# A change to a kernel

A Trainium2 kernel in raw Bass. Each change is traced through the code before it is run; then its result is given, and at the end why.

## The inputs

From the reference program:

~~~python
D_MODEL = 1024
BATCH = 1
SEQ = 256
DEPTH = 1
MEM_LEN = 256
EPS = 1e-6
NEG_INF = -1e30
BIG = 1e30
GLA_HEADS = 4
GLA_DK = 64
GLA_DV = 128
GLA_RANK = 16
GLA_TAU = 16.0
GLA_CHUNK = 64
NSA_HEADS = 8
NSA_KV_GROUPS = 2
NSA_HPG = NSA_HEADS // NSA_KV_GROUPS
NSA_DH = 64
CMP_BLOCK = 32
CMP_STRIDE = 16
CMP_HIDDEN = 128
SLC_BLOCK = 64
SLC_TOPK = 16
WINDOW = 512
Q_BLOCK = 128
REL_BUCKETS = 32
REL_MAX_DIST = 2048
XA_HEADS = 4
XA_DH = D_MODEL // XA_HEADS
PEER_HEADS = 8
PEER_NKEYS = 128
PEER_EXPERTS = PEER_NKEYS * PEER_NKEYS
PEER_TOPK = 16
PEER_DKEY = 128
PEER_TOKEN_CHUNK = 128
IN_SIZES = (GLA_HEADS * GLA_DK, GLA_HEADS * GLA_DK, GLA_HEADS * GLA_DV, GLA_HEADS * GLA_DV, GLA_RANK,
            NSA_HEADS * NSA_DH,
            NSA_KV_GROUPS * NSA_DH, NSA_KV_GROUPS * NSA_DH,
            NSA_KV_GROUPS * NSA_DH, NSA_KV_GROUPS * NSA_DH,
            NSA_KV_GROUPS * NSA_DH, NSA_KV_GROUPS * NSA_DH,
            NSA_HEADS * 3)
IN_COLS = sum(IN_SIZES)
def setup_inputs(seed=0):
    out = dict(first_inputs(seed))
    for name, value in second_inputs(seed + 1).items():
        if name != "x":
            out[name + "_2"] = value
    return out
def setup_inputs(seed=0):
    import zlib
    import numpy as np
    out = dict(_drawn_inputs(seed))
    spreads = {}
    factors = {'cmp_pos_k': 3.948,
     'norm_xattn': 5.137,
     'norm_mem': 4.408,
     'norm_mix_g_2': 4.223,
     'hgrn_lb_logits_2': 7.907,
     'hgrn_norm_g_2': 21.767,
     'hyena_conv_b_2': 27.736,
     'filt_b1_2': 7.199,
     'filt_freq1_2': 8.0,
     'filt_b2_2': 5.998,
     'filt_freq2_2': 27.942,
     'filt_decay_2': 4.368,
     'norm_ffn_g_2': 31.128,
     'norm_final_g_2': 22.975,
     'norm_ffn': 4.978}
    for name, (base, spread) in spreads.items():
        noise = np.random.default_rng([zlib.crc32(name.encode()), seed]).standard_normal(out[name].shape)
        drawn = base * np.exp(spread * noise) if base else spread * noise
        out[name] = jnp.asarray(drawn.astype(out[name].dtype))
    for name, factor in factors.items():
        out[name] = (out[name] * factor).astype(out[name].dtype)
    return out
~~~

## The kernel

This version passes the check below. Parts that the changes do not touch are left out, as marked.

~~~python
import itertools
from contextlib import ExitStack
from typing import NamedTuple
import concourse.bass as bass
from concourse import mybir
import numpy as np
T, D, P = 256, 1024, 128
NT, KD = T // P, D // P
EPS = 1e-6
NEG_INF = -1e30
GLA_H, GLA_DK, GLA_RANK = 4, 64, 16
GLA_TAU = 16.0
# ... lines 13 to 18 left out
PEER_H, NKEYS, TOPK = 8, 128, 16
HG_H = 8
# ... lines 21 to 24 left out
GROUP = 4
# ... lines 26 to 58 left out
    c["reset"] = np.tile((np.arange(T) % P != 0).astype(f), (P, 1))
# ... lines 60 to 79 left out
    def once(self):
        self.counter.sent += self.counter.by
        assert self.counter.sent == self.value, (self.counter.name, self.counter.sent, self.value)
        return self.counter.handle, self.counter.by
class Signal:
    def __init__(self, name, handle, by=1):
        self.name, self.handle, self.by, self.counted, self.sent = name, handle, by, 0, 0
    def next(self):
        self.counted += self.by
        return Mark(self, self.counted)
class Seq:
    def __init__(self, e):
        self.e, self.passed = e, {}
# ... lines 93 to 98 left out
    phases = 1
# ... lines 100 to 103 left out
    def scalar(self, q):
        pass
    def vector(self, q):
        pass
    def pool(self, q):
        pass
# ... lines 110 to 136 left out
def together(main, filler, every):
    for n, _ in enumerate(main):
        if n % every == 0:
            next(filler, None)
class Parts:
    def __init__(self, high, low, whole=None):
        self.high, self.low, self.marks, self.free = high, low, [None] * KD, None
        self.whole, self.whole_free = whole, None
# ... lines 145 to 149 left out
        self.nc, self.ctx, self.dram = nc, ctx, dram
# ... lines 151 to 161 left out
        self.whole = False
# ... lines 163 to 169 left out
    def mark(self, name):
        return self.sig(name).next()
    def sb(self, name, shape, ctx=None, dtype=F32):
        return (ctx or self.ctx).enter_context(self.nc.sbuf_tensor(name, shape, dtype))
    def bank(self, b, n=1):
        return self.psum[:, 512 * b:512 * (b + n)]
    def plan(self, step):
        self.steps.append(step)
        return step
# ... lines 179 to 181 left out
    def load(self, out, src, after=()):
# ... lines 183 to 200 left out
    def channels(self, src, acts, evac):
        self.submit(src, lambda unit: self.plan(Channels(self, unit, acts, evac)))
    def tokens(self, srcs, acts, cols, evac):
        whole = Tokens(self, acts, cols, srcs.shape[0], evac)
# ... lines 205 to 211 left out
    def __init__(self, c, out, src, after=()):
        slot = c.n_small % len(c.small_before)
        self.out, self.src, self.after = out, src, tuple(after) + tuple(c.fence) + (c.small_before[slot],)
# ... lines 215 to 227 left out
        self.unit.whole, self.unit.slot, self.unit.ready = self.ring, slot, c.landed[slot].next()
# ... lines 229 to 237 left out
        u.part, u.whole = part, None
# ... lines 239 to 243 left out
        u.ready = c.mark("weights_low_by_" + self.low_by)
# ... lines 245 to 248 left out
    def scalar(self, q):
        q.wait_ge(self.landed, self.part_free)
        q.e.activation(self.high, self.ring, ACT.Copy).then_inc(*self.rounded.once())
# ... lines 252 to 280 left out
        self.marks = list(acts.marks)
        self.done = c.mark("multiplied")
# ... lines 283 to 301 left out
    def scalar(self, q):
        self.evac.scalar(q, self.out, self.done)
    def vector(self, q):
        self.evac.vector(q, self.out, self.done)
    def pool(self, q):
        self.evac.pool(q, self.out, self.done)
class LateChannels(Channels):
    phases = 2
# ... lines 310 to 312 left out
    def scalar(self, q):
        yield
        self.evac.scalar(q, self.out, self.done)
    def vector(self, q):
        yield
        self.evac.vector(q, self.out, self.done)
    def pool(self, q):
        yield
        self.evac.pool(q, self.out, self.done)
def late_channels(c, srcs, acts, evac, make_norm, beside=()):
# ... lines 323 to 337 left out
    def __init__(self, c, acts, cols, n_units, evac):
        self.acts, self.cols, self.n_units, self.n_k, self.evac = acts, cols, n_units, KD // n_units, evac
class TokenUnit(Step):
    def __init__(self, c, whole, unit, n):
        self.whole, self.unit, self.n = whole, unit, n
# ... lines 343 to 346 left out
        self.marks = list(whole.acts.marks)
        self.done = c.mark("multiplied")
# ... lines 349 to 361 left out
        whole, w, acts = self.whole, self.weights, self.whole.acts
# ... lines 363 to 377 left out
    def scalar(self, q):
        if self.final:
            for i in range(NT):
                self.evacs[i].scalar(q, self.whole.out[i], self.done)
class Evac:
    def scalar(self, q, out, done):
        pass
    def vector(self, q, out, done):
        pass
    def pool(self, q, out, done):
        pass
class Keep(Evac):
    def __init__(self, dst, func=ACT.Copy, scale=1.0, after=()):
        self.dst, self.func, self.scale, self.after = dst, func, scale, after
    def out_of_psum(self, c):
        self.kept = c.mark("kept")
        c.last_kept = self.kept
        return self.kept
    def scalar(self, q, out, done):
        q.wait_ge(done, *self.after)
        q.e.activation(self.dst, out, self.func, bias=0.0, scale=self.scale).then_inc(*self.kept.once())
class Late(Evac):
    def __init__(self, dst, scale, c):
        self.dst, self.scale, self.c = dst, scale, c
    def out_of_psum(self, c):
        self.scaled = c.last_kept = c.mark("late_scaled")
        return self.scaled
    def vector(self, q, out, done):
        q.wait_ge(done)
        q.e.scalar_tensor_tensor(out=self.dst, in0=out, scalar=self.scale, in1=self.c.rms, op0=ALU.mult,
                                 op1=ALU.mult).then_inc(*self.scaled.once())
class AddToH(Evac):
    def __init__(self, c, h, n, squares):
        self.h, self.n, self.c, self.squares = h[:, n, :], n, c, squares
    def out_of_psum(self, c):
# ... lines 413 to 415 left out
    def vector(self, q, out, done):
        q.wait_ge(done)
        q.e.tensor_tensor(self.h, self.h, out, ALU.add).then_inc(*self.added.once())
    def pool(self, q, out, done):
        self.square.pool(q)
class Square(Step):
    def __init__(self, c, squares, k, x, after):
        self.out, self.x, self.after = squares.work[:, k, :], x, after
        self.extra = squares.free
        self.squared = squares.marks[k] = c.mark("squared")
    def pool(self, q):
        q.wait_ge(*self.after, *self.extra)
        q.e.tensor_tensor(self.out, self.x, self.x, ALU.mult).then_inc(*self.squared.once())
class Squares:
    def __init__(self, work, free=()):
        self.work, self.marks, self.free = work, [None] * KD, tuple(free)
# ... lines 432 to 440 left out
        last = q.e.matmul(self.out, self.ones, self.squares, start=self.k == 0, stop=self.k == KD - 1)
# ... lines 442 to 446 left out
        self.mean, self.root, self.ready = c.mark("mean_square"), c.mark("root"), c.mark("rstd")
# ... lines 448 to 455 left out
    def scalar(self, q):
        q.wait_ge(self.mean)
        q.e.activation(self.tmp, self.tmp, ACT.Sqrt).then_inc(*self.root.once())
class SquareGained(Step):
    def __init__(self, c, out, k, x, gain, after):
        self.out, self.x, self.gain, self.after = out[:, k, :], x, gain[:, k:k + 1], tuple(after)
        self.squared = c.mark("head_squared")
    def scalar(self, q):
        q.wait_ge(*self.after)
        q.e.activation(self.out, self.x, ACT.Square, bias=0.0, scale=self.gain).then_inc(*self.squared.once())
# ... lines 466 to 474 left out
        last = q.e.matmul(self.out, self.ones, self.squares, start=self.k == 0, stop=self.k == KD - 1)
# ... lines 476 to 479 left out
        self.c, self.tmp, self.both = c, tmp, both
        self.summed = [c.summed, c.summed_gained]
        self.mean, self.root, self.ready = c.mark("mean_square"), c.mark("root"), c.mark("rstd")
# ... lines 483 to 500 left out
    def __init__(self, c, x, gain, tmp, k):
        self.x, self.gain, self.tmp = x[:, k, :], gain[:, k:k + 1], tmp
    def vector(self, q):
        q.e.scalar_tensor_tensor(out=self.x, in0=self.x, scalar=self.gain, in1=self.tmp, op0=ALU.mult, op1=ALU.mult)
class NormalizeChunk(Step):
    def __init__(self, c, x, gain, out, tmp, parts, k):
        self.x, self.gain, self.out, self.tmp = x[:, k, :], gain[:, k:k + 1], out[:, k, :], tmp
        self.high, self.low, self.parts_free = parts.high[:, k, :], parts.low[:, k, :], parts.free
        self.normed, self.rounded, self.ready = c.mark("normed"), c.mark("acts_high"), c.mark("acts_low")
        parts.marks[k] = self.ready
# ... lines 511 to 515 left out
    def scalar(self, q):
        q.wait_ge(self.parts_free, self.normed)
        q.e.activation(self.high, self.out, ACT.Copy).then_inc(*self.rounded.once())
class GainedActs(Step):
    def __init__(self, c, x, gain, parts, k, after=()):
        self.x, self.gain, self.high, self.low = x, gain[:, k:k + 1], parts.high[:, k, :], parts.low[:, k, :]
        self.after, self.parts_free = tuple(after), parts.free
        self.rounded, self.ready = c.mark("acts_high"), c.mark("acts_low")
        parts.marks[k] = self.ready
    def scalar(self, q):
        q.wait_ge(self.parts_free, *self.after)
        q.e.activation(self.high, self.x, ACT.Identity, bias=0.0, scale=self.gain).then_inc(*self.rounded.once())
# ... lines 528 to 532 left out
    def __init__(self, c, x, gain, out, tmp, parts=None, after=()):
        self.x, self.gain, self.out, self.tmp, self.parts, self.after = x, gain, out, tmp, parts, tuple(after)
# ... lines 535 to 568 left out
    def __init__(self, c, x, parts, k, after=()):
        self.x, self.high, self.low, self.after = x, parts.high[:, k, :], parts.low[:, k, :], tuple(after)
        self.parts_free = parts.free
        self.rounded, self.ready = c.mark("acts_high"), c.mark("acts_low")
        parts.marks[k] = self.ready
    def scalar(self, q):
        q.wait_ge(self.parts_free, *self.after)
        q.e.activation(self.high, self.x, ACT.Copy).then_inc(*self.rounded.once())
    def vector(self, q):
        q.wait_ge(self.rounded)
        q.e.tensor_tensor(self.low, self.x, self.high.bitcast(F32), ALU.subtract).then_inc(*self.ready.once())
class Barrier(Step):
    def __init__(self, c):
        self.drained = {role: c.mark(role + "_drained") for role in ("tensor", "scalar", "vector", "pool")}
        c.fence = tuple(self.drained.values())
# ... lines 584 to 586 left out
    def scalar(self, q):
        q.e.drain().then_inc(*self.drained["scalar"].once())
        q.wait_ge(*self.drained.values())
    def vector(self, q):
        q.e.drain().then_inc(*self.drained["vector"].once())
        q.wait_ge(*self.drained.values())
    def pool(self, q):
        q.e.drain().then_inc(*self.drained["pool"].once())
        q.wait_ge(*self.drained.values())
def settle(c, q, role, ins):
    m = c.mark(role + "_settled")
    ins.then_inc(*m.once())
    q.wait_ge(m)
# ... lines 600 to 604 left out
    def __init__(self, c, xn, xr):
        self.xn, self.xr, self.marks = xn, xr, list(xn.marks)
        self.turned = xr.marks = [c.mark("reversed") for _ in range(KD)]
# ... lines 608 to 612 left out
class GateInputs(Step):
    phases = 3
    def __init__(self, c, whole, normed, small_w, small_came, glr, gates, w2, w2_came, gate):
        self.c, self.whole, self.small_w, self.glr, self.gates = c, whole, small_w, glr, gates
# ... lines 617 to 627 left out
        c, whole = self.c, self.whole
# ... lines 629 to 662 left out
    def __init__(self, c, gate, za, z_kept):
        self.c, self.gate, self.za, self.z_kept = c, gate, za, z_kept
        self.logged, self.ready = c.mark("gla_gate_log"), c.mark("gla_gate_ready")
# ... lines 666 to 676 left out
    def __init__(self, c, at, b, gate, ready):
        self.c, self.at, self.b, self.gate, self.ready, self.reset = c, at, b, gate, ready, c.reset[:, :]
        self.cleared, self.scanned = c.mark("gla_scores_cleared"), c.mark("gla_scanned")
    def pool(self, q):
        q.e.memset(self.at, 0.0).then_inc(*self.cleared.once())
# ... lines 682 to 686 left out
class GlaLevel(Step):
# ... lines 688 to 690 left out
        self.phases = 5 if m else 2
# ... lines 692 to 700 left out
    def vector(self, q):
        c, g, m = self.c, self.g, self.m
        if m:
            eu = g.e[:, self.u, :, :]
            bb, ee = halves(g.b[:, :, :], m), halves(eu, m)
# ... lines 706 to 757 left out
class HeadNorm(Step):
    phases = 5
    def __init__(self, c, o, hd, b, sq, tmp, tmp_free, gain, gated, ready):
        self.c, self.b, self.gain, self.ready = c, b, gain, tuple(ready)
# ... lines 762 to 781 left out
    def vector(self, q):
# ... lines 783 to 785 left out
        q.e.tensor_scalar(self.tmp, self.c.bank(self.b)[:, 0:T], 1.0 / P, EPS, ALU.mult, ALU.add).then_inc(
# ... lines 787 to 795 left out
class GlaHead(Step):
    phases = 6
# ... lines 798 to 800 left out
        self.mixed, self.taken = c.mark("gla_mixed"), c.mark("gla_taken")
# ... lines 802 to 805 left out
    def tensor(self, q):
# ... lines 807 to 811 left out
        q.e.matmul(c.bank(u)[:, P:T], vh[:, 1, :], g.at[:, r, j, 1, :], start=False, stop=True).then_inc(
# ... lines 813 to 820 left out
    def vector(self, q):
        yield
        yield from self.norm.vector(q)
class Gla:
    pass
def gla(c, ctx, q, k, gate, gate_ready, projected, v, values, gr, out_gain, o, finish_gates):
    g = Gla()
    g.q, g.k, g.v, g.projected, g.values = q, k, v, projected, values
# ... lines 829 to 832 left out
    g.at = c.sb("gla_scores", [P, 2, 2, NT, P], ctx)
    g.across = c.sb("gla_scores_across", [P, 2, 2, P], ctx)
    start = c.plan(GlaStart(c, g.at[:, :, :, :, :], g.b, gate, gate_ready))
    g.cleared, g.scanned = start.cleared, start.scanned
    g.operands_free, g.kept = [(), ()], None
    yield from pipeline(c, [lambda u, n=n, m=m: GlaLevel(c, g, n, m, u) for n, m in enumerate([P] + LEVELS + [0])], 2)
# ... lines 839 to 841 left out
    gated_ready = finish_gates()
    yield from pipeline(c, [lambda u, h=h: GlaHead(c, g, h, u, sq, tmp, tmp_free, out_gain, gr, o, gated_ready)
                            for h in range(GLA_H)], GLA_H)
class SwapGroups(Step):
    def __init__(self, c, kv, projected):
        self.c, self.kv, self.after = c, kv, list(projected)
# ... lines 848 to 858 left out
        self.after = [swap.swapped, pos_came] + list(swap.after)
        self.ready = c.mark("cmp_blocks")
# ... lines 861 to 874 left out
        self.c, self.raw, self.n, self.last, self.blocks, self.col = c, raw, n, n == n_units - 1, blocks, col
        self.ready, self.b, self.bank_free = ready, b, bank_free
# ... lines 877 to 892 left out
        self.ready = c.mark("cmp_hidden")
# ... lines 894 to 898 left out
def compress(c, s, kv, projected):
    srcs = [c.dram["cmp_k_w1"], c.dram["cmp_v_w1"]]
    after = list(projected) + [s.swap_came]
# ... lines 902 to 917 left out
    keys = c.plan(CompressedKeys(c, s.w2, s.w2_came, s.hid[:, 0, :, :], s.hid[:, 1, :, :], [hidden], s.k_cmp[:, :],
# ... lines 919 to 941 left out
class CompressedKeys(Step):
# ... lines 943 to 950 left out
    def tensor(self, q):
# ... lines 952 to 956 left out
        last.then_inc(*self.keys.once())
# ... lines 958 to 964 left out
    def vector(self, q):
        c, early = self.c, P // CMP_STRIDE - 1
        q.wait_ge(self.keys)
# ... lines 968 to 971 left out
class BranchGates(Step):
    def __init__(self, c, sig, gates, gates_kept, cmp_coef):
        self.c, self.sig, self.gates, self.gates_kept, self.cmp_coef = c, sig, gates, gates_kept, cmp_coef
        self.sigmoid, self.ready = c.mark("nsa_gate_sigmoid"), c.mark("nsa_gate_ready")
    def scalar(self, q):
        q.wait_ge(self.gates_kept)
        q.e.activation(self.sig[:, :, :], self.gates, ACT.Sigmoid).then_inc(*self.sigmoid.once())
# ... lines 979 to 983 left out
class Attend(Step):
    phases = 6
# ... lines 986 to 1007 left out
    def tensor(self, q):
        c, s, i, n, b0 = self.c, self.s, self.i, self.n, self.b0
        q_i = slice(P * i, P * i + P)
        q.wait_ge(*s.projected, *self.bank_free)
# ... lines 1012 to 1018 left out
        else:
            rows = slice(64 * self.g, 64 * self.g + 64)
            keys = s.kv[("ks", "kw")[self.branch]]
# ... lines 1022 to 1040 left out
    def vector(self, q):
# ... lines 1042 to 1066 left out
        q.wait_ge(s.gates_ready)
# ... lines 1068 to 1096 left out
class NsaOutputs(Step):
    phases = 5
# ... lines 1099 to 1158 left out
def nsa(c, ctx, s, q, kv, vt, o, projected, values, room):
# ... lines 1160 to 1168 left out
    first, second = chains
# ... lines 1170 to 1174 left out
def first_mixer(c, h, xn, work, tmp, mem_kv, spare):
    with ExitStack() as ctx:
# ... lines 1177 to 1193 left out
        gates = c.sb("nsa_gates", [P, NT, 24], ctx)
# ... lines 1195 to 1197 left out
        with ExitStack() as inner:
# ... lines 1199 to 1218 left out
            projected = [c.last_kept]
# ... lines 1220 to 1268 left out
        filler = projections()
# ... lines 1270 to 1315 left out
class AttendMemory(Step):
    phases = 6
# ... lines 1318 to 1329 left out
    def tensor(self, q):
        c, x, b = self.c, self.x, self.b
        tile = slice(P * self.i, P * self.i + P)
        q.wait_ge(*x.projected, *self.bank_free)
# ... lines 1334 to 1389 left out
    def scalar(self, q):
        self.split.scalar(q)
    def vector(self, q):
        self.split.vector(q)
# ... lines 1394 to 1421 left out
class Route(Step):
    phases = 3
# ... lines 1424 to 1460 left out
    def scalar(self, q):
# ... lines 1462 to 1472 left out
        q.e.activation(self.gates, self.gates, ACT.Exp).then_inc(*self.powers.once())
# ... lines 1474 to 1489 left out
    def vector(self, q):
        c, r = self.c, self.r
        heads = range(PEER_H)
# ... lines 1493 to 1513 left out
        q.e.tensor_tensor(self.gates, r.top, over(r.top[:, :, 0], TOPK, 2), ALU.subtract).then_inc(
# ... lines 1515 to 1519 left out
        q.e.tensor_tensor(self.res[:, 2, :, :], self.gates, over(self.zs, TOPK, 2), ALU.mult).then_inc(
# ... lines 1521 to 1528 left out
class Routing:
    def __init__(self, c, area, half_dim, q, sk, queries, pairs, gates_high, gates_low):
        self.half_dim, self.q, self.sk, self.queries, self.pairs = half_dim, q, sk, list(queries), pairs
        self.gates_high, self.gates_low = gates_high, gates_low
        at = [0]
# ... lines 1534 to 1558 left out
class Onehots(Step):
    phases = 2
# ... lines 1561 to 1598 left out
class ApplyGates(Step):
    def __init__(self, c, x, g, spread):
        self.c, self.x, self.g, self.spread, self.there = c, x, g, spread.spread, x.there
        gates = c.bank(spread.b, 2).rearrange("p (t a n) -> p a n t", t=GROUP, a=2)
# ... lines 1603 to 1611 left out
    def scalar(self, q):
        q.wait_ge(self.spread, self.copy_free)
        q.e.activation(self.copy, self.high, ACT.Copy).then_inc(*self.copied.once())
    def vector(self, q):
        there, copy = self.there, self.copy
        tokens = slice(GROUP * self.g, GROUP * self.g + GROUP)
        dst, kept = self.x.experts[:, 0:there, tokens], self.x.experts[:, there:NKEYS, tokens]
        q.wait_ge(self.copied)
        q.e.tensor_tensor(self.high[:, 0:there, :], copy[:, 0:there, :], self.low[:, 0:there, :],
                          ALU.add).then_inc(*self.added.once())
        q.e.tensor_tensor(kept, copy[:, there:NKEYS, :], self.low[:, there:NKEYS, :],
                          ALU.add).then_inc(*self.stored.once())
        q.wait_ge(self.added)
        q.e.tensor_tensor(dst, dst, self.high[:, 0:there, :], ALU.mult).then_inc(*self.applied.once())
class Hidden(Evac):
    def __init__(self, x, n, after):
        self.x, self.n, self.after = x, n, after
    def out_of_psum(self, c):
# ... lines 1630 to 1645 left out
    def vector(self, q, out, done):
        if self.gated:
            dst = self.x.experts[:, self.n, 0:self.gated]
            q.wait_ge(self.kept, self.stored)
            q.e.tensor_tensor(dst, out[:, 0:self.gated], dst, ALU.mult).then_inc(*self.multiplied.once())
# ... lines 1651 to 1656 left out
    def scalar(self, q):
        q.wait_ge(*self.gated, *self.coef_free)
        q.e.activation(self.high, self.src, ACT.Copy).then_inc(*self.rounded.once())
    def vector(self, q):
        q.wait_ge(self.rounded)
        q.e.tensor_tensor(self.low, self.src, self.high.bitcast(F32), ALU.subtract).then_inc(*self.ready.once())
# ... lines 1663 to 1706 left out
    def vector(self, q):
        self.evac.vector(q, self.c.bank(self.b)[:, 0:T], self.turned)
    def pool(self, q):
        self.evac.pool(q, None, None)
class Experts:
    pass
def peer(c, h, xn, work, tmp, gained, squares, name, gain, half_dim, wq, subkeys, down, up, following=()):
    n_q = 2 * PEER_H * half_dim // P
    with ExitStack() as ctx:
# ... lines 1716 to 1742 left out
        with ExitStack() as inner:
# ... lines 1744 to 1746 left out
            n_groups, used, finished, first = T // GROUP, 0, 0, 43
# ... lines 1748 to 1802 left out
class LowerBound(Step):
    def __init__(self, c, lbl, lb, one_minus, t2):
        self.c, self.lbl, self.lb, self.one_minus, self.t2 = c, lbl, lb, one_minus, t2
        self.shifted, self.powers, self.ready = c.mark("hg_lb_shifted"), c.mark("hg_lb_powers"), c.mark("hg_lb_ready")
    def vector(self, q):
        c, lb, one_minus, t2 = self.c, self.lb, self.one_minus, self.t2
        settle(c, q, "vector", q.e.tensor_tensor(lb, self.lbl[:, 0, :], self.lbl[:, 1, :], ALU.max))
        q.e.tensor_tensor(t2, self.lbl, over(lb, 2, 1), ALU.subtract).then_inc(*self.shifted.once())
        q.wait_ge(self.powers)
        settle(c, q, "vector", q.e.tensor_tensor(one_minus, t2[:, 0, :], t2[:, 1, :], ALU.add))
        settle(c, q, "vector", q.e.reciprocal(one_minus, one_minus))
        settle(c, q, "vector", q.e.tensor_tensor(lb, t2[:, 0, :], one_minus, ALU.mult))
        q.e.tensor_scalar(one_minus, lb, -1.0, 1.0, ALU.mult, ALU.add).then_inc(*self.ready.once())
# ... lines 1816 to 1854 stand in the diff
        self.at, self.after, self.cleared = at, after, c.mark("hg_scores_cleared")
    def pool(self, q):
        q.wait_ge(self.after)
        q.e.memset(self.at, 0.0).then_inc(*self.cleared.once())
class HgrnLevel(Step):
# ... lines 1860 to 1875 left out
    def vector(self, q):
        c, s, m = self.c, self.s, self.m
        if m:
# ... lines 1879 to 1881 left out
            q.wait_ge(s.scanned, *self.operands_free)
# ... lines 1883 to 1893 left out
            q.wait_ge(self.q_decayed, *s.projected)
# ... lines 1895 to 1901 left out
        else:
            q.wait_ge(*self.operands_free)
            q.e.tensor_tensor(self.kl[:, :, :], s.kf[:, :, :], s.kb[:, :, :], ALU.add).then_inc(
                *self.k_scaled.once())
            yield
        for part in range(2):
            yield
            heads = slice(4 * part, 4 * part + 4)
            b0 = 2 * self.u
            area = c.bank(b0, 2).rearrange("p (h i t) -> p h i t", h=4, i=NT)
            q.wait_ge(self.scored[part], s.cleared, self.kept_before[part])
# ... lines 1913 to 1927 left out
    def tensor(self, q):
# ... lines 1929 to 1935 left out
        else:
            yield
            q.wait_ge(*self.s.projected)
# ... lines 1939 to 1949 left out
class HgrnHead(Step):
# ... lines 1951 to 1957 left out
    def tensor(self, q):
        s, hd, out = self.s, self.hd, self.c.bank(self.b)
        v0, v1 = self.v[:, 0, P * hd:P * hd + P], self.v[:, 1, P * hd:P * hd + P]
        q.wait_ge(*self.after, *self.bank_free)
        q.e.matmul(out[:, 0:P], v0, s.at[:, hd, 0, :], start=True, stop=False)
        q.e.matmul(out[:, 0:P], v1, s.bwd[:, hd, :], start=False, stop=True)
        q.e.matmul(out[:, P:T], v0, s.fwd[:, hd, :], start=True, stop=False)
        q.e.matmul(out[:, P:T], v1, s.at[:, hd, 1, :], start=False, stop=True).then_inc(*self.mixed.once())
    def scalar(self, q):
        q.wait_ge(self.mixed, self.o_free)
# ... lines 1968 to 1997 stand in the diff
    for hd in range(HG_H):
        c.hg_taken = c.plan(HgrnHead(c, s, hd, v, o, o_free)).taken
        yield
class Activate(Step):
    def __init__(self, c, x, func, after):
        self.x, self.func, self.after, self.ready = x, func, after, c.mark("activated")
    def scalar(self, q):
        q.wait_ge(self.after)
        q.e.activation(self.x, self.x, self.func).then_inc(*self.ready.once())
class FilterLayer(Step):
    phases = 2
# ... lines 2009 to 2019 left out
    def vector(self, q):
# ... lines 2021 to 2023 left out
        q.e.tensor_scalar(hid, c.bank(self.b)[0:FILT_H, 0:T], self.bias, self.freq, ALU.add, ALU.mult).then_inc(
# ... lines 2025 to 2039 left out
    def __init__(self, c, decay, came):
        self.decay, self.came, self.ready = decay, came, c.mark("filt_decay")
    def scalar(self, q):
        q.wait_ge(*self.came)
        q.e.activation(self.decay, self.decay, ACT.Abs).then_inc(*self.ready.once())
class FilterTile(Step):
    phases = 3
# ... lines 2047 to 2067 left out
    def vector(self, q):
        f, i, both = self.f, self.i, self.both
# ... lines 2070 to 2077 left out
        q.e.tensor_tensor(both[:, i, 1, :], f.window[:, 0:D], f.window[:, D:2 * D], ALU.subtract).then_inc(
# ... lines 2079 to 2114 left out
class Transform(Step):
# ... lines 2116 to 2125 left out
    def tensor(self, q):
# ... lines 2127 to 2130 left out
        last.then_inc(*self.transformed.once())
    def scalar(self, q):
        q.wait_ge(self.transformed)
        q.e.activation(self.dst, self.c.bank(self.b), ACT.Copy).then_inc(*self.kept.once())
class TurnU(Step):
# ... lines 2136 to 2145 left out
            last = q.e.transpose(self.c.bank(self.b)[:, P * i:P * i + P], self.u[:, P * i:P * i + P], self.c.ident[:, :])
        last.then_inc(*self.turned.once())
    def scalar(self, q):
        q.wait_ge(self.turned)
# ... lines 2150 to 2175 stand in the diff
        self.u, self.x0 = u[:, n, :], x0[:, n, :]
        self.b = c.take_bank()
        self.bank_free = c.bank_free[self.b]
        self.mixed, self.taken, self.gated = c.mark("hy_mixed"), c.mark("hy_taken"), c.mark("hy_gated")
# ... lines 2180 to 2187 left out
    def vector(self, q):
# ... lines 2189 to 2192 left out
        q.e.scalar_tensor_tensor(out=self.u, in0=c.bank(self.b)[:, 0:T], scalar=1.0 / T, in1=self.u, op0=ALU.mult,
                                 op1=ALU.add).then_inc(*self.taken.once())
# ... lines 2195 to 2197 left out
    def scalar(self, q):
        self.split.scalar(q)
class ShortConv(Evac):
    def __init__(self, c, n, dst, into=None, lent=None):
        self.c, self.n, self.dst, self.into, self.lent = c, n, dst, into, lent
    def out_of_psum(self, c):
# ... lines 2204 to 2215 left out
    def vector(self, q, out, done):
        c, n, dst = self.c, self.n, self.dst
# ... lines 2218 to 2222 left out
        q.e.scalar_tensor_tensor(out=dst[:, 0:T - 1], in0=out[:, 1:T], scalar=conv_w[:, 2, n:n + 1],
                                 in1=dst[:, 0:T - 1], op0=ALU.mult, op1=ALU.add).then_inc(*self.taken.once())
        if self.into is not None:
            q.wait_ge(self.taken)
            q.e.tensor_tensor(self.into, self.into, dst, ALU.mult).then_inc(*self.made.once())
class Gated(Evac):
    def __init__(self, dst, gate, ready):
        self.dst, self.gate, self.ready = dst, gate, ready
    def out_of_psum(self, c):
        self.taken = c.last_gated = c.mark("branch_taken")
        return self.taken
    def vector(self, q, out, done):
        q.wait_ge(done, self.ready)
        q.e.tensor_tensor(self.dst, out, self.gate, ALU.mult).then_inc(*self.taken.once())
class Merge(Evac):
    def __init__(self, ya, gate):
        self.ya, self.gate = ya, gate
    def out_of_psum(self, c):
# ... lines 2241 to 2243 left out
    def vector(self, q, out, done):
# ... lines 2245 to 2247 left out
        q.e.tensor_tensor(self.ya, self.ya, self.gate, ALU.add).then_inc(*self.merged.once())
def second_mixer(c, h, xn, work, gained, make_norm, following):
    w = c.dram["w_in_2"]
    with ExitStack() as ctx:
        x0 = c.sb("hy_x0", [P, KD, T], ctx)
        u = c.sb("hy_u", [P, KD, T], ctx)
        og = c.sb("hg_og", [P, KD, T], ctx)
        sga = c.sb("gate_a", [P, KD, T], ctx)
        sgb = c.sb("gate_b", [P, KD, T], ctx)
        o = work
        with ExitStack() as inner:
            q = c.sb("hg_q", [P, HG_H, T], inner)
            zf = c.sb("hg_zf", [P, HG_H, T], inner)
# ... lines 2261 to 2272 stand in the diff
                    yield
                c.flush(c.dram["w_in_2_v"][0][0], c.dram["w_in_2_v"][0][1])
                s.projected = [c.plan(Activate(c, q[:, :, :], ACT.Silu, c.last_kept)).ready]
                yield
                for half in range(2):
                    cols = slice(512 * half, 512 * half + 512)
                    yield from c.tokens(c.dram["w_in_2_v"][half], xn, 512, lambda i, cols=cols: Keep(v[:, i, cols]))
# ... lines 2280 to 2293 stand in the diff
                    pass
                c.whole = False
# ... lines 2296 to 2306 stand in the diff
            tmps = c.sb("hg_tmp", [P, 2, T], inner)
            x = c.sb("hy_x", [P, T], inner)
            lent = []
            def convolved():
                for n in range(KD):
                    c.channels(w[32 + n], xn, ShortConv(c, n, x0[:, n, :]))
                    yield
                    c.channels(w[40 + n], xn, ShortConv(c, 8 + n, u[:, n, :]))
                    yield
                    c.channels(w[48 + n], xn, ShortConv(c, 16 + n, x[:, :], u[:, n, :], lent))
                    yield
            filler = convolved()
            heads, tmps_free = [], [(), ()]
            def head(b, hd):
# ... lines 2321 to 2326 stand in the diff
                pass
            c.low_by = "vector"
            c.flush(c.dram["w_branch_a_2"][0], c.dram["w_branch_a_2"][1])
# ... lines 2330 to 2337 left out
        ut = c.sb("hy_ut", [P, NT, D], ctx)
        fu = c.sb("hy_fu", [P, NT, 2, D], ctx)
        fk = c.sb("hy_fk", [P, NT, 2, D], ctx)
        for k in range(KD):
            c.plan(SplitActs(c, o[:, k, :], xn, k, heads))
        def branch_a():
            for n in range(KD):
                c.channels(c.dram["w_branch_a_2"][n], xn, Gated(ya[:, n, :], sga[:, n, :], gates_ready))
                yield
        filler = branch_a()
        for n in range(KD):
            turned_u = c.plan(TurnU(c, u, ut, n, [u_ready])).kept
        for j in range(NT):
            for a in range(2):
# ... lines 2352 to 2369 stand in the diff
            c.plan(Hyena(c, y, basis, u, x0, xn, n, [spectrum.ready], [branch_a_done]))
        for n in range(KD):
            c.channels(c.dram["w_branch_b_2"][n], xn, Merge(ya[:, n, :], sgb[:, n, :]))
# ... lines 2373 to 2376 left out
        gained = Parts(*(c.sb(f"acts_spare_2_{x}", [P, KD, T], ctx, F32R) for x in ("high", "low")))
        squares = to_h(c, c.dram["w_out_2"], xn, h, work, gained, c.gain("norm_ffn_g_2"), following)
    return gained, squares
class Came(Step):
    def __init__(self, c, marks, filled=()):
        self.marks, self.filled = list(marks), list(filled)
    def tensor(self, q):
        q.wait_ge(*self.marks, *self.filled)
    def scalar(self, q):
        q.wait_ge(*self.marks)
    def vector(self, q):
        q.wait_ge(*self.marks)
    def pool(self, q):
        q.wait_ge(*self.marks)
class FillOnes(Step):
    def __init__(self, c):
        self.c, self.filled = c, c.mark("ones_filled")
    def vector(self, q):
        q.e.memset(self.c.ones[:, :], 1.0).then_inc(*self.filled.once())
class Gains(Step):
    def __init__(self, c, out, a, b):
        self.out, self.a, self.b = out, a, b
    def vector(self, q):
        q.e.tensor_tensor(self.out, self.a, self.b, ALU.mult)
class Finish(Step):
    def __init__(self, stored):
        self.stored = stored
    def sync(self, q):
        q.wait_ge(self.stored)
def program(nc, dram, out):
    with ExitStack() as ctx:
# ... lines 2408 to 2423 left out
        c.masks = c.sb("masks", [P, 2 * len(LEVELS), P])
        c.reset = c.sb("reset", [P, T])
        both = c.sb("both", [P, T])
# ... lines 2427 to 2432 stand in the diff
            mem_kv = (c.sb("mem_k", [P, KD, T], shared), c.sb("mem_v", [P, NT, D], shared))
            squares = first_mixer(c, h, xn, work, tmp, mem_kv, spare)
            squares = cross_attention(c, h, xn, work, tmp, mem_kv, spare, squares,
# ... lines 2436 to 2438 left out
        with ExitStack() as between:
            gained = Parts(*(c.sb(f"acts_gained_{x}", [P, KD, T], between, F32R) for x in ("high", "low")))
# ... lines 2441 to 2562 left out
~~~

## The check

Each version is built for the chip and then run in the instruction-level simulator with its race detector on. The run must end, and the outputs must be finite and agree with the reference within bounds. A version can fail by a data race, a semaphore race, a deadlock, NaN or inf, wrong values, a read of memory that it has not written, or a refusal by the build. The simulator fills memory that was never written with NaN and refuses most reads of bytes that still belong to an earlier tile.

## Change 1, to the kernel above

~~~diff
--- before.py
+++ after.py
@@ -1816,39 +1816,42 @@
     def scalar(self, q):
         q.wait_ge(self.shifted)
         q.e.activation(self.t2, self.t2, ACT.Exp).then_inc(*self.powers.once())
-class HgrnKeys(Step):
-    phases = 2
-    def __init__(self, c, z, k, lb, one_minus, projected, ready):
-        self.z, self.k, self.lb, self.one_minus, self.after = z, k, lb, one_minus, [projected]
-        self.bound_ready = ready
-        self.sigmoids, self.bounded, self.logged = c.mark("hg_sigmoids"), c.mark("hg_bounded"), c.mark("hg_logged")
-        self.c, self.scaled = c, c.mark("hg_scaled")
-    def scalar(self, q):
-        q.wait_ge(*self.after)
+class HgrnKeys(Evac):
+    def __init__(self, c, z, k, lb, one_minus, bound_ready):
+        self.c, self.z, self.k, self.lb, self.one_minus, self.bound_ready = c, z, k, lb, one_minus, bound_ready
+    def out_of_psum(self, c):
+        self.late = Late(self.z, 1.0, c)
+        taken = self.late.out_of_psum(c)
+        self.sigmoids, self.scaled = c.mark("hg_sigmoids"), c.mark("hg_scaled")
+        self.bounded = c.last_bounded = c.mark("hg_bounded")
+        return taken
+    def vector(self, q, out, done):
+        self.late.vector(q, out, done)
+    def scalar(self, q, out, done):
+        q.wait_ge(self.late.scaled)
         q.e.activation(self.k, self.z, ACT.Sigmoid, scale=-1.0)
         q.e.activation(self.z, self.z, ACT.Sigmoid).then_inc(*self.sigmoids.once())
-        yield
+    def pool(self, q, out, done):
+        q.wait_ge(self.sigmoids, self.bound_ready)
+        q.e.tensor_scalar(self.z, self.z, self.one_minus, self.lb, ALU.mult, ALU.add).then_inc(*self.scaled.once())
+        q.e.tensor_scalar(self.k, self.k, self.one_minus, None, ALU.mult)
+        q.wait_ge(self.scaled)
+        q.e.tensor_scalar(self.z, self.z, 2.0 ** -62, None, ALU.max).then_inc(*self.bounded.once())
+class HgrnLogs(Step):
+    def __init__(self, c, z, bounded):
+        self.z, self.bounded, self.logged = z, bounded, c.mark("hg_logged")
+    def scalar(self, q):
         q.wait_ge(self.bounded)
         q.e.activation(self.z, self.z, ACT.Ln).then_inc(*self.logged.once())
-    def vector(self, q):
-        k, z = self.k, self.z
-        q.wait_ge(self.bound_ready, self.sigmoids)
-        for hd in range(HG_H):
-            q.e.tensor_scalar(k[:, hd, :], k[:, hd, :], self.one_minus[:, hd:hd + 1], None, ALU.mult)
-            last = q.e.tensor_scalar(z[:, hd, :], z[:, hd, :], self.one_minus[:, hd:hd + 1], self.lb[:, hd:hd + 1],
-                                     ALU.mult, ALU.add)
-        last.then_inc(*self.scaled.once())
-        q.wait_ge(self.scaled)
-        q.e.tensor_scalar(z, z, 2.0 ** -62, None, ALU.max).then_inc(*self.bounded.once())
 class HgrnScan(Step):
-    def __init__(self, c, zf, zb, bf, bb, heads, logged):
-        self.c, self.zf, self.zb, self.bf, self.bb, self.heads, self.logged = c, zf, zb, bf, bb, heads, logged
+    def __init__(self, c, z, b, heads, back, logged):
+        self.c, self.z, self.b, self.heads, self.back, self.logged = c, z, b, heads, back, logged
         self.reset, self.scanned = c.reset[:, :], c.mark("hg_scanned")
     def vector(self, q):
         q.wait_ge(self.logged)
         for hd in self.heads:
-            q.e.tensor_tensor_scan(self.bf[:, hd, :], self.reset, self.zf[:, hd, :], 0.0, ALU.mult, ALU.add)
-            last = q.e.tensor_tensor_scan(self.bb[:, hd, ::-1], self.reset, self.zb[:, hd, ::-1], 0.0, ALU.mult, ALU.add)
+            b, z = (x[:, hd, ::-1] if self.back else x[:, hd, :] for x in (self.b, self.z))
+            last = q.e.tensor_tensor_scan(b, self.reset, z, 0.0, ALU.mult, ALU.add)
         last.then_inc(*self.scanned.once())
 class HgrnClear(Step):
     def __init__(self, c, at, after):
@@ -1968,30 +1971,20 @@
         q.e.activation(self.o[:, self.hd, :], self.c.bank(self.b)[:, 0:T], ACT.Copy).then_inc(*self.taken.once())
 class Hgrn:
     pass
-def hgrn(c, ctx, s, q, zf, zb, projected, v, o, finish):
-    lb = c.sb("hg_lb", [P, KD], ctx)
-    one_minus = c.sb("hg_one_minus", [P, KD], ctx)
-    t2 = c.sb("hg_t2", [P, 2, KD], ctx)
-    lbl = c.gain("lb").rearrange("p (l k) -> p l k", l=2)
-    ready = c.plan(LowerBound(c, lbl, lb[:, :], one_minus[:, :], t2[:, :, :])).ready
-    s.q = q
-    s.kf = c.sb("hg_kf", [P, HG_H, T], ctx)
-    s.kb = c.sb("hg_kb", [P, HG_H, T], ctx)
-    both = [HgrnKeys(c, z[:, :, :], k[:, :, :], lb, one_minus, projected, ready) for z, k in ((zf, s.kf), (zb, s.kb))]
-    for _ in range(HgrnKeys.phases):
-        for keys in both:
-            c.plan(keys)
-            yield
+def hgrn(c, ctx, s, q, zf, zb, bounded, v, o, finish):
+    logged = [c.plan(HgrnLogs(c, z[:, :, :], mark)).logged for z, mark in ((zf, bounded[0]), (zb, bounded[1]))]
     s.bf = c.sb("hg_bf", [P, HG_H, T], ctx)
     s.bb = c.sb("hg_bb", [P, HG_H, T], ctx)
-    for hd in range(0, HG_H, 2):
-        s.scanned = c.plan(HgrnScan(c, zf, zb, s.bf, s.bb, (hd, hd + 1), keys.logged)).scanned
-        yield
+    yield
+    for back, (z, b) in enumerate(((zf, s.bf), (zb, s.bb))):
+        for hd in range(0, HG_H, 4):
+            s.scanned = c.plan(HgrnScan(c, z, b, range(hd, hd + 4), back, logged[back])).scanned
+            yield
     s.places = [(zf, zb), (c.sb("hg_q2", [P, HG_H, T], ctx), c.sb("hg_k2", [P, HG_H, T], ctx))]
     s.at = c.sb("hg_scores", [P, HG_H, NT, P], ctx)
     s.fwd = c.sb("hg_scores_fwd", [P, HG_H, P], ctx)
     s.bwd = c.sb("hg_scores_bwd", [P, HG_H, P], ctx)
-    s.cleared = c.plan(HgrnClear(c, s.at[:, :, :, :], projected)).cleared
+    s.cleared = c.plan(HgrnClear(c, s.at[:, :, :, :], bounded[1])).cleared
     s.operands_free, s.kept = [(), ()], [None, None]
     yield from pipeline(c, [lambda u, n=n, m=m: HgrnLevel(c, s, n, m, u) for n, m in enumerate([P] + LEVELS + [0])], 2)
     o_free = finish()
@@ -2150,26 +2143,24 @@
         q.e.activation(self.dst, self.c.bank(self.b)[:, 0:T].rearrange("p (i c) -> p i c", i=NT), ACT.Copy).then_inc(
             *self.kept.once())
 class Spectrum(Step):
-    def __init__(self, c, fu, fk, y, ut, j, ready):
+    def __init__(self, c, fu, fk, y, o, j, ready):
         self.c, self.after, self.y = c, list(ready), [y[:, j, a, :] for a in range(2)]
         self.uc, self.us, self.kc, self.ks = fu[:, j, 0, :], fu[:, j, 1, :], fk[:, j, 0, :], fk[:, j, 1, :]
-        self.t1, self.t2 = ut[:, 0, :], ut[:, 1, :]
-        self.product, self.real = [c.mark("spectrum_product") for _ in range(2)], c.mark("spectrum_real")
+        self.t1, self.t2 = (o[:, k:k + 4, :].rearrange("p k t -> p (k t)") for k in (0, 4))
+        self.product, self.real = c.mark("spectrum_product"), c.mark("spectrum_real")
         self.ready = c.mark("spectrum_ready")
     def pool(self, q):
         q.wait_ge(*self.after)
-        q.e.tensor_tensor(self.t2, self.us, self.ks, ALU.mult).then_inc(*self.product[0].once())
-        q.wait_ge(self.real)
-        q.e.tensor_tensor(self.t2, self.us, self.kc, ALU.mult).then_inc(*self.product[1].once())
+        q.e.tensor_tensor(self.t2, self.us, self.ks, ALU.mult).then_inc(*self.product.once())
     def vector(self, q):
         q.wait_ge(*self.after)
-        settle(self.c, q, "vector", q.e.tensor_tensor(self.t1, self.uc, self.kc, ALU.mult))
-        q.wait_ge(self.product[0])
+        q.e.tensor_tensor(self.t1, self.uc, self.kc, ALU.mult)
+        settle(self.c, q, "vector", q.e.tensor_tensor(self.y[1], self.uc, self.ks, ALU.mult))
+        q.wait_ge(self.product)
         q.e.tensor_tensor(self.y[0], self.t1, self.t2, ALU.subtract).then_inc(*self.real.once())
         q.wait_ge(self.real)
-        settle(self.c, q, "vector", q.e.tensor_tensor(self.t1, self.uc, self.ks, ALU.mult))
-        q.wait_ge(self.product[1])
-        q.e.tensor_tensor(self.y[1], self.t1, self.t2, ALU.add).then_inc(*self.ready.once())
+        settle(self.c, q, "vector", q.e.tensor_tensor(self.t1, self.us, self.kc, ALU.mult))
+        q.e.tensor_tensor(self.y[1], self.y[1], self.t1, ALU.add).then_inc(*self.ready.once())
 class Hyena(Step):
     def __init__(self, c, y, basis, u, x0, xn, n, ready, parts_after):
         self.c, self.y, self.basis, self.n, self.after = c, y, basis, n, list(ready)
@@ -2261,12 +2252,21 @@
             zb = c.sb("hg_zb", [P, HG_H, T], inner)
             v = c.sb("hg_v", [P, NT, D], inner)
             z = [zf[:, n, :] for n in range(KD)] + [zb[:, n, :] for n in range(KD)]
-            late_channels(c, [w[8 + n] for n in range(2 * KD)], gained, lambda n: Late(z[n], 1.0, c), make_norm)
+            s = Hgrn()
+            s.q = q
+            s.kf = c.sb("hg_kf", [P, HG_H, T], inner)
+            s.kb = c.sb("hg_kb", [P, HG_H, T], inner)
+            k = [s.kf[:, n, :] for n in range(KD)] + [s.kb[:, n, :] for n in range(KD)]
+            keys = []
+            def make_keys(n):
+                hd = n % KD
+                keys.append(HgrnKeys(c, z[n], k[n], c.lb[:, hd:hd + 1], c.one_minus[:, hd:hd + 1], c.bound_ready))
+                return keys[-1]
+            late_channels(c, [w[8 + n] for n in range(2 * KD)], gained, make_keys, make_norm)
             c.whole = True
             c.flush(w[0], w[1])
-            projected = c.last_kept
+            bounded = [keys[KD - 1].bounded, keys[2 * KD - 1].bounded]
             c.rotation = [4, 5, 6]
-            s = Hgrn()
             def more():
                 for n in range(KD):
                     c.channels(w[n], xn, Keep(q[:, n, :]))
@@ -2280,14 +2280,24 @@
                 c.flush(w[24], w[25])
                 s.values = [c.last_kept]
                 yield
-                for first, dst in ((24, og), (56, sga), (64, sgb)):
-                    for n in range(KD):
-                        c.channels(w[first + n], xn, Keep(dst[:, n, :]))
-                        yield
+                for n in range(KD):
+                    c.channels(w[24 + n], xn, Keep(og[:, n, :]))
+                    yield
+                for n in range(KD):
+                    c.channels(w[56 + n], xn, Keep(sga[:, n, :]))
+                    yield
+                for n in range(KD):
+                    c.channels(w[64 + n], xn, Keep(sgb[:, n, :], ACT.Sigmoid))
+                    if n == 2:
+                        gates.append(c.plan(Activate(c, og[:, :, :], ACT.Silu, c.last_kept)).ready)
+                    if n == 3:
+                        gates.append(c.plan(Activate(c, sga[:, :, :], ACT.Sigmoid, c.last_kept)).ready)
+                    yield
             def in_turns(units):
                 for n, _ in enumerate(units):
-                    c.whole = n % 2 == 0
+                    c.whole = n < 14 or n % 2 == 0
                     yield
+            gates = []
             filler = in_turns(more())
             def finish():
                 for _ in filler:
@@ -2296,11 +2306,11 @@
                 c.low_by = "pool"
                 c.flush(w[32], w[40])
                 return xn.whole_free
-            together(hgrn(c, inner, s, q, zf, zb, projected, v, o, finish), filler, 1)
+            for n, _ in enumerate(hgrn(c, inner, s, q, zf, zb, bounded, v, o, finish)):
+                for _ in range(4 if n == 0 else 2 if 4 < n < 9 else 1):
+                    next(filler, None)
+            gated_ready, gates_ready = gates
             c.barrier()
-        gated_ready = c.plan(Activate(c, og[:, :, :], ACT.Silu, c.last_kept)).ready
-        for x in (sga, sgb):
-            gates_ready = c.plan(Activate(c, x[:, :, :], ACT.Sigmoid, c.last_kept)).ready
         both = c.sb("filters", [P, NT, 2, D], ctx)
         with ExitStack() as inner:
             sq = c.sb("hg_sq", [P, HG_H, T], inner)
@@ -2321,6 +2331,9 @@
                 norm = HeadNorm(c, o, hd, b, sq, tmps, tmps_free, c.gain("hgrn_norm_g_2"), og, [c.hg_taken, gated_ready])
                 heads.append(norm.normed)
                 return norm
+            next(filler)
+            next(filler)
+            next(filler)
             together(pipeline(c, [lambda b, hd=hd: head(b, hd) for hd in range(HG_H)], 2), filler, 2)
             together(filters(c, inner, both), filler, 1)
             for _ in filler:
@@ -2352,18 +2365,19 @@
                 for half in range(2):
                     c.plan(Transform(c, fk, [both[:, i, a, :] for i in range(NT)], basis, came, j, a, half,
                                      [c.filters_made]))
-                    next(filler, None)
         y = both
+        next(filler)
+        next(filler)
+        transformed = [c.transform_kept]
         for j in range(NT):
             for a in range(2):
                 for half in range(2):
                     c.plan(Transform(c, fu, [ut[:, i, :] for i in range(NT)], basis, came, j, a, half, [turned_u]))
-        transformed = [c.transform_kept]
+            spectrum = c.plan(Spectrum(c, fu, fk, y, o, j, transformed + [c.transform_kept] + xn.marks))
+            transformed.append(spectrum.ready)
+            next(filler)
         for _ in filler:
             pass
-        for j in range(NT):
-            spectrum = c.plan(Spectrum(c, fu, fk, y, ut, j, transformed))
-            transformed = transformed + [spectrum.ready]
         c.flush(c.dram["w_branch_b_2"][0], c.dram["w_branch_b_2"][1])
         branch_a_done = xn.free
         for n in range(KD):
@@ -2427,6 +2441,9 @@
         gg = c.sb("gain_product", [P, KD])
         came += [c.load(c.masks[:, :, :], dram["masks"]), c.load(c.reset[:, :], dram["reset"])]
         c.plan(Came(c, came, [c.plan(FillOnes(c)).filled]))
+        c.lb, c.one_minus, at = (c.sb(n, [P, KD * w]) for n, w in (("hg_lb", 1), ("hg_one_minus", 1), ("hg_t", 2)))
+        c.bound_ready = c.plan(LowerBound(c, c.gain("lb").rearrange("p (l k) -> p l k", l=2), c.lb[:, :],
+                                          c.one_minus[:, :], at[:, :].rearrange("p (l k) -> p l k", l=2))).ready
         c.plan(Gains(c, gg[:, :], c.gain("norm_final"), c.gain("norm_mix_g_2")))
         with ExitStack() as shared:
             spare = Parts(*(c.sb(f"acts_spare_{x}", [P, KD, T], shared, F32R) for x in ("high", "low")))
~~~

### Trace

1. Hunks in order.
   - HgrnKeys becomes an evac per channel (z, k, marks hg_sigmoids, hg_scaled, hg_bounded), with its arithmetic on GpSimd. HgrnLogs is new, and HgrnScan takes one direction.
   - hgrn() loses lb and its keys, gets `bounded`, and plans logs, then four scans of 4 heads.
   - Spectrum takes scratch from `o`, with one pool product.
   - second_mixer: kf and kb are allocated earlier; `make_keys` is new.
   - more(): gates are activated inside the filler, and sgb through `Keep(..., ACT.Sigmoid)`. `c.whole` is true for n < 14.
   - The hgrn loop has its own fill counts, and the Activates after the barrier go.
   - Three `next(filler)` come before the head pipeline.
   - The Transform and Spectrum loops are rearranged.
   - program(): c.lb, c.one_minus, hg_t and LowerBound move to the start.

2. Key evac, one unit. Vector: Late waits `done`, writes z, increments late_scaled. Scalar: `q.wait_ge(self.late.scaled)`, writes k from z, then z in place with sigmoids. Pool: waits sigmoids and bound_ready, writes z with scaled, writes k, waits scaled, writes z with bounded. Does the max read a stale z? The wait on scaled closes it. Does anything order the unmarked k write before bounded? The Trainium skill describes each GpSimd core as a strict FIFO, and an instruction as complete only when all eight cores are. The bounded instruction comes after the k write on every core, so its mark covers k.

3. Legality. GpSimd sees only SBUF: z, k, [P,1] slices of lb and one_minus, all fp32. PSUM is read only by Late on Vector. `out_of_psum` returns late.scaled as the bank release; Vector is the only PSUM reader, so the release is not early.

4. Are marks emitted in the order counted? Each of hg_sigmoids, hg_scaled and hg_bounded is created once per unit in out_of_psum and sent from one engine. LateChannels yields before scalar, vector and pool alike, so these follow the same step order as late_scaled. `once` then sees 1, 2, ..., 16.

5. Could the engines block one another? Scalar of unit n waits on Vector of unit n, which waits for the matmul; Pool waits on Scalar. Rounded weights for unit n precede its evac on each queue. bound_ready comes from LowerBound, at the program's start, whose only cross-engine exchange is shifted (Vector) to powers (Scalar). No cycle is visible. The late_channels body is left out.

6. LowerBound early. It reads c.gain("lb") after `Came`, where Vector waits on the loads; the following Gains reads other gains on the same ground. The load list is left out. `ready` is on the last op, after settled writes of lb, so Pool may read both tiles. The permanent growth is 32 + 32 + 64 bytes per partition.

7. Logs and scans. bounded[0] is value 8 (keys[7]), bounded[1] is 16 (keys[15]). Both come from Pool in order, so 8 covers all zf and 16 all zb. Logged values 1 and 2 gate the forward and backward scans. Scans: forward 0-3, 4-7, backward 0-3, 4-7; reversed slices apply to both b and z, and reset stays unreversed as in the removed line. s.scanned is the last mark on Vector and covers all four. HgrnLevel waits on it before using zf and zb as places. kf and kb are reached through bounded, logged, scanned.

8. What waits left with the removed HgrnKeys? Scalar's wait on projected is replaced by late.scaled; Vector's on bound_ready and sigmoids moved to Pool. HgrnClear waits bounded[1], which implies the old projected. kf and kb lie in the same `inner` stack but are now written during late_channels, beside zf and zb. Who held those bytes before is in lines left out.

9. Fill counts. Yield 0 gives 4 fills, yields 1-4 one each, so 8 before the first level, as with the old eight yields. The ninth fill flushes and sets s.projected, as earlier. Yields 5-8 give two. `finish` drains the filler, so `gates` holds exactly two entries at the unpack; `gates` is bound before the generator first runs.

10. Gates. At sgb n = 2, og is Silu'd on c.last_kept; at n = 3, sga. Is the last sga Keep planned by then? flush names two upcoming sources, which points to a lookahead of two, so at n = 3 four sgb units have been submitted and sga is past. The submit body is left out. At n = 2, og is eight further units back. Each is activated once, and the later Activates are removed.

11. sgb has no ready mark now. Its Keep writes on Scalar are all planned before `c.barrier()`, since finish flushes first; Merge reads afterwards. The barrier's drains and waits close it.

12. c.whole for n < 14 makes more units read xn.whole. `finish` returns xn.whole_free after the flush, and HgrnHead waits on o_free before writing o. That orders the extra whole reads.

13. The three early convolved fills submit w[32], w[40], w[48], in the order flush prefetched, after the barrier that separates x from the old inner tiles. The generator yields 24 times, so a bare next cannot run dry. ShortConv's waits on `lent` are partly left out.

14. Spectrum scratch: `o[:, 0:4, :]` and `o[:, 4:8, :]` flatten to [P, 1024], matching uc. Is o still read? SplitActs reads o on Scalar, then on Vector after rounded; xn.marks are its ready marks at this point, and both Pool and Vector wait on them. Hyena resets those marks only later. Closed by `transformed + [c.transform_kept] + xn.marks`.

15. y is `both`, read by the fk transforms. `transformed` starts with the last fk kept, and that copy follows its matmul, so the reads are finished. For j = 0, fu[0] is covered by the kept mark taken after its four transforms; j = 1 likewise.

16. Within Spectrum: t1 is unmarked, but the settled y[1] product is later on Vector, whose queue is strict FIFO, and its mark follows t1. y[0] waits product. `real` precedes rewriting t1, which is settled before the final add. The sum uc·ks + us·kc is complete. Pool's t2 at j = 1 waits j = 0's spectrum.ready, so the subtraction has read it. ut is no longer overwritten, which the j = 1 transforms need.

17. branch_a: two fills, one per j, then the drain, eight units in all; xn.free is read after the flush, so Hyena's writes to xn still wait on them.

18. No fault follows from the printed lines. The riskiest access is Spectrum's scratch in o, closed by xn.marks; next is the sga activation at n = 3, which rests on a short lookahead. The forecast is a pass.

Verdict before the run: it passes the check (chance of passing: 80 in 100).

### Result

The version passed the check. It also gave the right result on a Trainium2 chip.

## Why change 1 passed

A near version failed with a data race:

~~~text
RaceCondition: Single-core race (core 0)
READ(work) without proper synchronization with prior op WRITE(work) which is DVE instruction #1719, but this READ is only synchronized with DVE instructions through #1718.
Prior Instruction I-9877 : DVE TensorTensor wait:S[acts_low]>=80 out=[dt.float32@work_set:[[2048, 128], [1, 1024]]] in=[dt.float32@hy_fu_set:[[4096, 128], [1, 1024]], dt.float32@hy_fk_set:[[4096, 128], [1, 1024]]] op=AluOpType.mult 
[cut]
~~~

From that version to this one:

~~~diff
--- before.py
+++ after.py
@@ -2156,5 +2156,5 @@
         q.wait_ge(*self.after)
         q.e.tensor_tensor(self.t1, self.uc, self.kc, ALU.mult)
-        q.e.tensor_tensor(self.y[1], self.uc, self.ks, ALU.mult)
+        settle(self.c, q, "vector", q.e.tensor_tensor(self.y[1], self.uc, self.ks, ALU.mult))
         q.wait_ge(self.product)
         q.e.tensor_tensor(self.y[0], self.t1, self.t2, ALU.subtract).then_inc(*self.real.once())
~~~

`Spectrum` was most likely to break at its scratch `t1`. Vector writes it with no mark, `q.e.tensor_tensor(self.t1, self.uc, self.kc, ALU.mult)`, and reads it back two instructions later in the subtract into `y[0]`. The only wait printed between them other than the settle is `q.wait_ge(self.product)`, Pool's mark, which says nothing of Vector's own writes.

The line that keeps it right is `settle(self.c, q, "vector", q.e.tensor_tensor(self.y[1], ...))`. Its mark is sent by the instruction after the `t1` product, and Vector waits for it, so both products are done before the subtract.

The near version drops only that settle. Its message names a DVE TensorTensor multiply of 1024 elements per partition from `hy_fu_set` and `hy_fk_set` into `work_set`. As `o = work`, and as its wait is on `acts_low`, one of the marks in `self.after`, that is the first `t1` product. It is DVE instruction #1719 and the read is ordered only through #1718. The reading instruction is cut off; the subtract is likely.

The rule comes from the message and from the Trainium skill's Vector engine page: a same-engine read after write is not made safe by program order or the DRAIN. That page also measured that one intervening DVE op removes the staleness, and the `y[1]` product intervenes, so whether the near version goes wrong on a chip is not shown.

The trace in hindsight. Step 16 decided it: it names the unmarked `t1` and the settled `y[1]` product whose mark follows it, and that settle is all that the near version lacks.

One small false step: 13 says "w[32], w[40], w[48], in the order flush prefetched", but the printed call is `c.flush(w[32], w[40])`, two sources, so w[48] is not named there. The conclusion does not rest on it.

Steps 5, 6, 8, 10 and 13 leaned on left-out lines: the `late_channels` body, the load list, earlier holders of the `kf`/`kb` bytes, the submit lookahead, the `lent` waits. The passing run, and the right result on a chip, settle these for this version. Step 18 ranked the scratch in `o` riskiest, which fits the near fault's buffer, though it named `xn.marks` rather than the settle.

To carry over. When a change merges settled Vector products into an unmarked pair, check that a later Vector mark is both sent and waited on, or that an explicit drain stands, before the first Vector read of either result; here the wait on Pool's mark, `product`, does not cover it.
